# A change to a kernel

A Trainium2 kernel in Tile. Each change is traced through the code before it is run; then its result is given, and at the end why.

## The inputs

From the reference program:

~~~python
D_MODEL = 1024
BATCH = 1
SEQ = 1024
DEPTH = 1
DEC_BATCH = 8
DEC_SEQ = 8
PAST_LEN = 8192
PAGE_SIZE = 128
D_MIX = D_MODEL
POOL_WIDTH = D_MIX // 2
POOL_WINDOWS = (2, 4, 8, 16)
POOL_GROUPS = len(POOL_WINDOWS)
POOL_GROUP_DIM = POOL_WIDTH // POOL_GROUPS
POOL_BUF = max(POOL_WINDOWS) - 1
GLA_WIDTH = D_MIX - POOL_WIDTH
GLA_HEADS = 4
GLA_DV = GLA_WIDTH // GLA_HEADS
GLA_DK = GLA_DV // 2
GLA_KEY_WIDTH = GLA_HEADS * GLA_DK
GLA_RANK = 16
GLA_TAU = 16.0
GLA_CHUNK = 64
LN_EPS = 1e-5
RMS_EPS = 1e-6
DEEPNORM_ALPHA = (2.0 * DEPTH) ** 0.25
DEEPNORM_BETA = (8.0 * DEPTH) ** -0.25
SPLITS = (POOL_WIDTH, POOL_WIDTH, GLA_KEY_WIDTH, GLA_KEY_WIDTH, GLA_WIDTH, GLA_WIDTH, GLA_RANK)
D_IN = sum(SPLITS)
SPLIT_IDX = [int(i) for i in np.cumsum(SPLITS)[:-1]]
kernel_name = "hybrid_pool_gla_deepnorm_step"
_first_inputs = setup_inputs
_narrow_inputs = setup_inputs
~~~

The reference program's inputs, by name, type and shape:

~~~text
x_prompt: float32 [1, 1024, 1024]
x_sample: float32 [8, 8, 1024]
state_pool: float32 [1, 8, 15, 512]
state_gla: float32 [1, 8, 4, 64, 128]
w_in: float32 [1, 1024, 2576]
w_pool_map: float32 [1, 4, 128, 128]
pool_scale: float32 [1, 512]
w_gla_a2: float32 [1, 16, 256]
b_gla_a: float32 [1, 256]
gla_norm_g: float32 [1, 512]
w_out: float32 [1, 1024, 1024]
ln_g: float32 [1, 1024]
ln_b: float32 [1, 1024]
~~~

## The kernel

This version passes the check below. Parts that the changes do not touch are left out, as marked.

~~~python
from contextlib import ExitStack
import concourse.bass as bass
import concourse.tile as tile
from concourse import mybir
from concourse._compat import with_exitstack
F32 = mybir.dt.float32
FR = mybir.dt.float32r
I32 = mybir.dt.int32
ALU = mybir.AluOpType
AF = mybir.ActivationFunctionType
AX = mybir.AxisListType
PSUM = bass.MemoryType.PSUM
D = 1024
NP = 1024
NS = 64
NT = NP + NS
CH = [(0, 384), (384, 384), (768, 320)]
NB = 8
HIST = 15
SEG = 8
ALPHA = 2.0 ** 0.25
LN_EPS = 1e-5
RMS_EPS = 1e-6
TAU = 16.0
LIMIT = 60.0
EXT2 = HIST + 256 + NB * (HIST + SEG)
EXP_LN = "natural_log_exp_and_others"
def chunk_of(tok):
    for i, (o, n) in enumerate(CH):
        if o <= tok < o + n:
            return i, tok - o
    raise ValueError(tok)
class Body:
    def __init__(self, tc, io, flag, safe):
        self.tc, self.nc, self.io, self.flag, self.safe = tc, tc.nc, io, flag, safe
        self.u = "s" if safe else "f"
        self.slot, self.due = 0, []
    def pool(self, name, bufs=1, side="left", space=None):
        kw = {"space": space} if space is not None else {"side": side}
        cm = self.tc.tile_pool(name=f"{name}{self.u}", bufs=bufs, **kw)
        p = cm.__enter__()
        self.cms[name] = cm
        return p
    def close(self, name):
        self.cms.pop(name).__exit__(None, None, None)
    def split(self, hi, lo, raw, on_hi=None, on_lo=None):
        if on_hi is None:
            self.nc.scalar.activation(hi.bitcast(FR), raw, AF.Copy)
        else:
            on_hi.tensor_copy(hi.bitcast(FR), raw)
        (on_lo or self.nc.vector).tensor_tensor(lo.bitcast(FR), raw, hi, op=ALU.subtract)
    def mm3(self, ps, ahi, alo, bhi, blo, first, last):
        nc = self.nc
        nc.tensor.matmul(ps, ahi.bitcast(FR), bhi.bitcast(FR), start=first, stop=False)
        nc.tensor.matmul(ps, ahi.bitcast(FR), blo.bitcast(FR), start=False, stop=False)
        nc.tensor.matmul(ps, alo.bitcast(FR), bhi.bitcast(FR), start=False, stop=last)
    def mm2(self, ps, both, bhi, blo, first, last):
        nc = self.nc
        one = lambda st, sp: nc.tensor.matmul(ps, both.bitcast(FR), bhi.bitcast(FR), start=st, stop=sp)
        if first:
            one(True, False)
        nc.tensor.matmul(ps[:64], both[:, :64].bitcast(FR), blo.bitcast(FR), start=False, stop=False)
        if not first:
            one(False, last)
    def later(self, delay, fn):
        self.due.append((self.slot + delay, fn))
    def tick(self, upto=None):
        lim = self.slot if upto is None else upto
        run = [d for d in self.due if d[0] <= lim]
        self.due = [d for d in self.due if d[0] > lim]
        for _, fn in sorted(run, key=lambda d: d[0]):
            fn()
        self.slot += 1
    def emit(self):
        self.cms = {}
        tc, nc, io, safe = self.tc, self.nc, self.io, self.safe
# ... lines 77 to 84 left out
        ident = const.tile([128, 128], F32, name="ident")
        mask = const.tile([128, 128], F32, name="mask")
        smask = const.tile([NS, NS], F32, name="smask")
        bmask = const.tile([NS, NB], F32, name="bmask")
        wmap = const.tile([128, 2, 4, 128], F32, name="wmap")
        hist = const.tile([128, 4, NB, HIST], F32, name="hist")
        corr = const.tile([128, 4, 16], F32, name="corr")
        vecs = const.tile([128, 10], F32, name="vecs")
        wa2 = const.tile([48, 256], F32, name="wa2")
        eps = const.tile([128, 2], F32, name="eps")
        dec = const.tile([128, 2, 16], F32, name="dec")
        self.kt8 = const.tile([NS, 256], F32, name="kt8")
        npool = const.tile([128, 4, 9, HIST], F32, name="npool")
# ... lines 98 to 100 left out
        self.ones = const.tile([128, 128], F32, name="ones")
        ones = self.ones
        if safe:
            self.B = self.pool("bs").tile([128, 2, NT], F32, name="Bs")
        ep = self.pool("ep", 1)
        et = self.pool("et", 2)
        wmr = ep.tile([128, 4, 128], F32, name="wmr")
        onesf = ep.tile([128, 128], F32, name="onesf")
        wa2r = ep.tile([48, 256], F32, name="wa2r")
        wa2t = ep.tile([48, 2, 256], F32, name="wa2t")
        sel = ep.tile([48, 2], F32, name="sel")
        wvp = self.pool("wv", 1, "right")
        xt = [xp.tile([128, 8, 2 * CH[i][1] + (NS if i == 2 else 0)], F32, tag=f"xc{i}", name=f"xc{i}")
# ... lines 114 to 116 left out
        wv = [wvp.tile([128, 2, 8, 264], F32, name=f"wv{i}") for i in range(2)]
        raws = {}
        def load_piece(what, i, k0, step, *more):
            both = []
            for w, j, kk in ((what, i, k0),) + more:
                pool, tag = (rawp, "raw") if w == "v" and (j, kk) != (1, 0) else (hlp, "hl")
                n = 264 if w == "v" else CH[j][1]
                raws[w, j, kk] = pool.tile([128, 4, n], F32, tag=tag, name=tag)
                both.append((raws[w, j, kk], io["wv"][j] if w == "v" else io[f"xt{j}"], kk))
            for k in range(0, 4, step):
                for t, src, kk in both:
                    nc.sync.dma_start(t[:, k:k + step], src[:, kk + k:kk + k + step])
        def split_piece(what, i, k0, step, *more):
            for k in range(0, 4, step):
                for w, j, kk in ((what, i, k0),) + more:
                    hi, lo = (wv[j][:, 0], wv[j][:, 1]) if w == "v" else (xt_hi[j], xt_lo[j])
                    ks = slice(kk + k, kk + k + step)
                    self.split(hi[:, ks], lo[:, ks], raws[w, j, kk][:, k:k + step])
                    if (w, j) == ("x", 2):
                        nc.vector.tensor_copy(xt[2][:, ks, 320:384].bitcast(FR), lo[:, ks, 256:])
            for key in ((what, i, k0),) + more:
                raws.pop(key)
# ... lines 139 to 141 left out
        rst = ep.tile([128, 384], F32, name="rst")
        rst2 = ep.tile([128, 320], F32, name="rst2")
# ... lines 144 to 146 left out
        warm = et.tile([128, 512], F32, tag="ab", name="warm")
        nc.gpsimd.memset(warm, 0.0)
        psw = psg.tile([128, 512], F32, tag="g", name="psw")
# ... lines 150 to 155 left out
        def load_w(i):
            if i < 16:
                t = rawp.tile([128, 8, 128], F32, tag="raw", name="raw")
                nc.sync.dma_start(t, io["wm"][base[order[i][0]] + order[i][1]])
            else:
                t = rawp.tile([128, 1024], F32, tag="raw", name="raw")
                nc.sync.dma_start(t, io["w_out"][i - 16])
            raws["w", i] = t
        def split_w(i):
            t = hlp.tile([128, 2, 8, 128] if i < 16 else [128, 2, 1024], F32, tag="hl", name="hl")
            self.split(t[:, 0], t[:, 1], raws.pop(("w", i)), on_lo=nc.gpsimd if i < 16 else None)
            wt[i] = t
        self.v = {}
        fat = {}
        EQ = EK = None
        if not safe:
            EQ = ep.tile([128, 2, NT], F32, name="EQ")
            EK = ep.tile([128, 2, NT], F32, name="EK")
        tiles = [(0, 0, 128), (0, 128, 128), (0, 256, 128), (1, 0, 128), (1, 128, 128), (1, 256, 128),
                 (2, 0, 128), (2, 128, 128), (2, 256, 64)]
        def v_mm(ps, t, half, k):
            c, o, n = tiles[t]
            if n == 128:
                self.mm3(ps[:, :264], xt_hi[c][:, k, o:o + n], xt_lo[c][:, k, o:o + n],
                         wv[half][:, 0, k], wv[half][:, 1, k], k == 0, k == 7)
            else:
                self.mm2(ps[:, :264], xt[c][:, k, o:o + 2 * n], wv[half][:, 0, k], wv[half][:, 1, k], k == 0, k == 7)
        def v_group(t, half, ps=None):
            c, o, n = tiles[t]
            if ps is None:
                ps = psp.tile([128, 512], F32, tag="p", name="psv")
                for k in range(8):
                    v_mm(ps, t, half, k)
            if half == 0:
                self.v[t] = vmp.tile([128, 4, 128], F32, tag="vm", name="vm")
                fat[t] = et.tile([128, 3, 16], F32, tag="fa", bufs=4, name="fa")
            src, cs = ps[:n], slice(8 * half, 8 * half + 8)
            if n < 128:
                src = et.tile([128, 384], F32, tag="ab", name="vs")[:n]
# ... lines 195 to 200 left out
        def g_steps(c):
            o, n = CH[c]
            st = {}
            def s1():
                ps = psg.tile([48, 512], F32, tag="g", name="psfa")
                for t in range(3 * c, 3 * c + 3):
                    _, to, tn = tiles[t]
                    nc.tensor.transpose(ps[:, to:to + tn], fat[t][:tn].rearrange("t a r -> t (a r)"), ident[:tn, :tn])
                st["fa"] = et.tile([48, 384], F32, tag="faT", name="faT")
                nc.vector.tensor_copy(st["fa"][:, :n].bitcast(FR), ps[:, :n])
            def s2(p):
                ps = psg.tile([128, 512], F32, tag="g", name="psgl")
                nc.tensor.matmul(ps[:, :n], wa2[:, p * 128:(p + 1) * 128].bitcast(FR), st["fa"][:, :n].bitcast(FR),
                                 start=True, stop=True)
                ab = et.tile([128, 384], F32, tag="ab", name="ab")
                mn = et.tile([128, 384], F32, tag="mn", name="mn")
                bb = et.tile([128, 384], F32, tag="bb", name="bb")
                b = self.bias[:, p:p + 1]
                nc.scalar.activation(ab[:, :n], ps[:, :n], AF.Abs, bias=b)
                nc.vector.tensor_scalar(mn[:, :n], ps[:, :n], b, 0.0, op0=ALU.add, op1=ALU.min)
                nc.scalar.activation(ab[:, :n], ab[:, :n], AF.Exp, scale=-1.0)
                nc.scalar.activation(ab[:, :n], ab[:, :n], AF.Ln, bias=1.0)
                nc.vector.tensor_tensor(mn[:, :n], mn[:, :n], ab[:, :n], op=ALU.subtract)
                dst = self.B[:, p, o:o + n] if safe else bb[:, :n]
                nc.vector.tensor_tensor_scan(dst, (rst if c < 2 else rst2)[:, :n], mn[:, :n], 0.0,
                                             op0=ALU.mult, op1=ALU.add)
                if not safe:
                    nc.vector.tensor_scalar(dst, dst, -LIMIT * TAU, None, op0=ALU.max)
                st[p] = dst
            def s2e(p):
                dst = st[p]
                if not safe:
                    nc.scalar.activation(EQ[:, p, o:o + n], dst, AF.Exp, scale=1.0 / TAU)
                    nc.scalar.activation(EK[:, p, o:o + n], dst, AF.Exp, scale=-1.0 / TAU)
            def s3():
                for i in range(3):
                    if c < 2:
# ... lines 238 to 262 left out
        for half in range(2):
            for t in range(3):
                ps0[half, t] = psg.tile([128, 512], F32, tag="g", name="psv")
# ... lines 266 to 275 left out
        later = {
            (0, 1, 2): [("s", "x", 2, 0), ("w", 1)],
            (1, 0, 0): [("lr",)],
            (1, 0, 1): [("s", "x", 2, 4)],
            (2, 1, 0): [("sw", 0), ("w", 2)],
        }
        def low_rank_weight():
            self.split(wa2t[:, 0], wa2t[:, 1], wa2r, on_hi=nc.vector)
            nc.vector.tensor_scalar(wa2t[:, 1], wa2t[:, 1], sel[:, 0:1], None, op0=ALU.mult)
            nc.vector.scalar_tensor_tensor(wa2.bitcast(FR), wa2t[:, 0], sel[:, 1:2], wa2t[:, 1],
                                           op0=ALU.mult, op1=ALU.add)
# ... lines 287 to 289 left out
        for c in range(3):
            for half in range(2):
                for i, t in enumerate(range(3 * c, 3 * c + 3)):
                    if (c, half) != (0, 0):
                        v_group(t, half, ps0.get((half, t)))
                    for op in later.get((c, half, i), ()):
                        if op[0] == "lr":
                            low_rank_weight()
# ... lines 298 to 306 left out
            for d, fn in zip((1, 3, 4, 5, 6, 7) if c < 2 else (0, 1, 2, 1, 2, 3), g_steps(c)):
                self.later(d, fn)
        self.close("wv")
        if not safe:
            self.later(6, self.emit_flag)
            self.later(8, self.emit_flag2)
        kq = self.pool("kq", 1, "right")
        self.K = kq.tile([128, 2, NT], F32, name="K")
        self.Q = kq.tile([128, 2, NT], F32, name="Q")
        self.poolst = {}
        def group(i, c):
            chain = None
            kind, m = order[i]
            o, n = CH[c]
            ps = psp.tile([128, 512], F32, tag="p", name="psm")
            for k in range(8):
                self.mm3(ps[:, :n], wt[i][:, 0, k], wt[i][:, 1, k], xt_hi[c][:, k], xt_lo[c][:, k], k == 0, k == 7)
            src = ps[:, :n]
            if kind == "k":
                if safe:
                    nc.vector.tensor_copy(self.K[:, m, o:o + n], src)
                else:
                    nc.vector.tensor_tensor(self.K[:, m, o:o + n], src, EK[:, m, o:o + n], op=ALU.mult)
            elif kind == "q":
                if safe:
                    nc.vector.tensor_scalar(self.Q[:, m, o:o + n], src, 0.125, None, op0=ALU.mult)
                else:
                    nc.vector.scalar_tensor_tensor(self.Q[:, m, o:o + n], src, 0.125, EQ[:, m, o:o + n],
# ... lines 335 to 337 left out
            elif kind == "gp":
                sg = self.sgp.tile([128, 384], F32, tag="sg", name="sg")
# ... lines 340 to 342 left out
            else:
                sg = self.sgp.tile([128, 384], F32, tag="sg", name="sg")
# ... lines 345 to 350 left out
            self.tick()
            if chain is not None:
                chain()
            if c == 0:
                split_w(i + 1)
                load_w(i + 3)
            if c == 1 and i == 15:
                self.transition()
        for i in range(4):
            for c in range(3):
                group(i, c)
        self.split(wmap[:, 0], wmap[:, 1], wmr)
        nc.scalar.activation(ones.bitcast(FR), onesf, AF.Copy)
        self.close("et")
        self.close("ep")
        pmp = self.pool("pm", 1)
        self.sgp = self.pool("sg", 1 if safe else 2)
        self.pmix = pmp.tile([128, 4, NT], F32, name="pmix")
        self.glp = self.pool("gl", 1)
        self.ptp = self.pool("pt", 2, "right")
        self.S = None
        for c in range(9):
            steps = self.gla_steps(c)
            at = [2 * c, 2 * c + 1, 2 * c + 3] if c < 8 else [11, 16, 17, 19]
            for w, step in zip(at, steps):
                self.later(w, step)
        wo, wraw, mixt, xres = {}, {}, {}, {}
        def load_wo(k):
            if k < 6:
                t = lnp.tile([128, D], F32, tag="hh", bufs=3, name="wr")
            else:
                t = rawp.tile([128, D], F32, tag="raw", name="wr")
            nc.sync.dma_start(t, io["w_out"][k])
            wraw[k] = t
        def split_wo(k):
            if k in (3, 6):
                wo["t"] = xp.tile([128, 3 if k == 3 else 2, 2, 1024], F32, tag=f"xc{k // 6}", name="wo")
            wo[k] = wo["t"][:, k % 3]
            self.split(wo[k][:, 0], wo[k][:, 1], wraw.pop(k))
        def load_res(t):
            n = tiles[t][2]
            xres[t] = lnp.tile([128, D], F32, tag="xr", bufs=2, name="xr")
            nc.sync.dma_start(xres[t][:n], io["x"][t * 128:t * 128 + n])
        def split_mix(t):
            n = tiles[t][2]
            m = lnp.tile([128, 8, 2, n], F32, tag="mx", bufs=1 if self.safe else 2, name="mx")
            for h, src in ((0, self.pmix[:, :, t * 128:t * 128 + n]), (1, self.v[t][:, :, :n])):
                hi, lo = m[:, 4 * h:4 * h + 4, 0], m[:, 4 * h:4 * h + 4, 1]
                nc.scalar.activation(hi.bitcast(FR), src, AF.Copy)
                nc.vector.tensor_tensor(lo.bitcast(FR), src, hi, op=ALU.subtract)
            mixt[t] = m
        def transition():
            split_mix(0)
            split_w(17)
        self.transition = transition
        for i in range(4, 16):
            if i == 14:
                assert not self.due
                nc.gpsimd.dma_start(io["o_npool"], npool)
                for name in ["gl", "pt", "kq"]:
                    self.close(name)
                lnp = self.pool("ln", 1)
                lng = lnp.tile([128, 2, D], F32, name="lng")
                nc.gpsimd.dma_start(lng[:, 0], io["ln_g"].partition_broadcast(128))
                nc.gpsimd.dma_start(lng[:, 1], io["ln_b"].partition_broadcast(128))
                load_res(0)
                load_res(1)
# ... lines 418 to 427 left out
        def out_tile(t):
            n = tiles[t][2]
            m = mixt.pop(t)
            ps = [psp.tile([128, 512], F32, tag="p", name="pso0"), psg.tile([128, 512], F32, tag="g", name="pso1")]
            pieces = [(0, 0, 512), (1, 512, 512)] if t != TAIL else [(0, 0, 512), (1, 512, 256), (2, 768, 256)]
            if t == TAIL:
                ps.append(psg.tile([128, 512], F32, tag="g", name="pso2"))
            loop = [(k, q) for k in range(8) for q in pieces]
            if t > 0:
                loop.sort(key=lambda kq: kq[1])
            for k, (h, o, wd) in loop:
                if True:
                    w = wo[k][:, :, o:o + wd]
                    if n == 128:
                        self.mm3(ps[h][:, :wd], m[:, k, 0], m[:, k, 1], w[:, 0], w[:, 1], k == 0, k == 7)
                    else:
                        self.mm2(ps[h], m[:, k].rearrange("p a t -> p (a t)"), w[:, 0], w[:, 1], k == 0, k == 7)
            if t == TAIL:
                rest = [(p, q, self.sample_state_mm(p, q)) for p, q in LAST_STATES]
            hh = lnp.tile([128, D], F32, tag="hh", bufs=3, name="hh")
            x = xres.pop(t)
            st = lnp.tile([128, 4, 6], F32, tag="st", bufs=2, name="st")
            if n < 128:
                lo = lnp.tile([NS, D], F32, name="lores")
# ... lines 452 to 455 left out
            for h, o, wd in pieces:
                s = slice(o, o + wd)
                nc.vector.scalar_tensor_tensor(hh[:n, s], x[:n, s], ALPHA if n == 128 else 1.0, ps[h][:n, :wd],
                                               op0=ALU.mult, op1=ALU.add)
                for j in range(s.start, s.stop, pieces[-1][2]):
                    nc.vector.bn_stats(st[:n, ns], hh[:n, j:j + pieces[-1][2]])
                    ns += 1
            mv = lnp.tile([128, 4], F32, tag="mv", bufs=2, name="mv")
# ... lines 464 to 484 left out
        for j, t in enumerate(OUT_ORDER):
# ... lines 486 to 492 left out
            if j == 6:
                for p in range(2):
                    for q in range(2):
                        if (p, q) not in LAST_STATES:
                            self.sample_state_out(p, q, self.sample_state_mm(p, q))()
        for name in ["ln", "sg", "pm"]:
            self.close(name)
        if safe:
            self.close("bs")
        for name in ["vm", "raw", "hl", "const", "xc", "psg", "psp"]:
            self.close(name)
    def sample_state_prep(self):
        nc = self.nc
        t = self.xp.tile([128, 2, 2048], F32, tag="xc2", name="s1")
        self.s1 = t[:, 0].rearrange("k (p b v) -> k p b v", p=2, b=NB)
        self.km = t[:NS, 1].rearrange("k (b c) -> k b c", b=NB)
        nc.sync.dma_start(self.s1, self.io["s0"])
        nc.gpsimd.tensor_tensor(self.km, self.kt8.unsqueeze(1).broadcast_to([NS, NB, 256]),
                                self.bmask.unsqueeze(2).broadcast_to([NS, NB, 256]), op=ALU.mult)
        for p in range(2):
            nc.gpsimd.tensor_tensor(self.s1[:, p], self.s1[:, p],
                                    self.dec[:, p, 8:16].unsqueeze(2).broadcast_to([128, NB, 128]), op=ALU.mult)
    def sample_state_mm(self, p, q):
        nc = self.nc
        pp = self.psg.tile([128, 512], F32, tag="g", name="pss")
        for b in range(4):
            for h in range(2):
                hd = 2 * p + h
                nc.tensor.matmul(pp[64 * h:64 * h + 64, b * 128:(b + 1) * 128],
                                 self.km[:, 4 * q + b, hd * 64:(hd + 1) * 64], self.v8[:NS, hd],
                                 start=True, stop=True)
        return pp
    def sample_state_out(self, p, q, pp, pool=False):
        nc = self.nc
        sv = self.s1[:, p, 4 * q:4 * q + 4]
        if pool:
            sc = self.hlp.tile([128, 512], F32, tag="hl", name="sc")
            nc.scalar.activation(sc, pp, AF.Copy)
            pp = sc
        (nc.gpsimd if pool else nc.vector).tensor_tensor(sv, sv, pp.rearrange("k (b v) -> k b v", b=4), op=ALU.add)
        return lambda: nc.sync.dma_start(self.io["o_ss"][:, p, 4 * q:4 * q + 4], sv)
    def emit_flag(self):
        nc = self.nc
        mn = self.flag.tile([128, 1], F32, name="mn1")
        nc.vector.tensor_reduce(mn, self.dec, axis=AX.XY, op=ALU.min)
        self.mn = mn
    def emit_flag2(self):
        nc, mn = self.nc, self.mn
        ps = self.psg.tile([1, 512], F32, tag="g", name="psfl")
        nc.tensor.transpose(ps[:, :128], mn, self.ident)
        m2 = self.flag.tile([1, 2], F32, name="m2")
        nc.vector.tensor_reduce(m2[:, 0:1], ps[:, :128], axis=AX.X, op=ALU.min)
        nc.vector.tensor_scalar(m2[:, 1:2], m2[:, 0:1], FLAG_MIN, None, op0=ALU.is_lt)
        self.flag_i = self.flag.tile([1, 1], I32, name="flag_i")
        nc.vector.tensor_copy(self.flag_i, m2[:, 1:2])
    def pool_steps(self, g, c, src):
        nc, pt = self.nc, self.ptp
        o, n = CH[c]
        w = 2 ** (g + 1)
        width = HIST + n if c < 2 else EXT2
        ue = pt.tile([128, EXT2], F32, tag="ue", bufs=2, name="ue")
        np_ = n if c < 2 else 256
        prev = self.poolst.get(g)
        if prev is None:
            nc.gpsimd.memset(ue[:, :HIST], 0.0)
        else:
            nc.vector.tensor_copy(ue[:, :HIST], prev[:, 384:384 + HIST])
        self.poolst[g] = ue
        nc.scalar.activation(ue[:, HIST:HIST + np_], src[:, :np_], AF.Copy)
        segs = None
        if c == 2:
            segs = ue[:, HIST + 256:].rearrange("p (b s) -> p b s", b=NB)
            nc.scalar.activation(segs[:, :, HIST:], src[:, np_:].rearrange("p (b s) -> p b s", b=NB), AF.Copy)
            nc.gpsimd.tensor_copy(segs[:, :, :HIST], self.hist[:, g])
            nc.gpsimd.tensor_copy(self.npool[:, g, 0], ue[:, 256:256 + HIST])
            nc.gpsimd.tensor_copy(self.npool[:, g, 1:], segs[:, :, SEG:])
        def chain():
            cur = ue
            for s in range(g + 1):
                d = 2 ** s
                nxt = pt.tile([128, EXT2], F32, tag="ws", bufs=2, name="ws")
                lo = 2 * d - 1
                nc.vector.tensor_tensor(nxt[:, lo:width], cur[:, lo:width], cur[:, lo - d:width - d], op=ALU.add)
                cur = nxt
            if c == 0:
                nc.vector.tensor_tensor(cur[:, HIST:HIST + 16], cur[:, HIST:HIST + 16], self.corr[:, g], op=ALU.mult)
            hl = pt.tile([128, 2, 384], F32, tag="pdhl", bufs=1 if self.safe else 2, name="pdhl")
            pd = pt.tile([128, 384], F32, tag="pd", bufs=1, name="pd")
            nc.vector.scalar_tensor_tensor(pd[:, :np_], cur[:, HIST:HIST + np_], 1.0 / w, ue[:, HIST:HIST + np_],
                                           op0=ALU.mult, op1=ALU.subtract)
            if c == 2:
                cs = cur[:, HIST + 256:EXT2].rearrange("p (b s) -> p b s", b=NB)
                nc.vector.scalar_tensor_tensor(pd[:, np_:n].rearrange("p (b s) -> p b s", b=NB), cs[:, :, HIST:],
                                               1.0 / w, segs[:, :, HIST:], op0=ALU.mult, op1=ALU.subtract)
            self.split(hl[:, 0, :n], hl[:, 1, :n], pd[:, :n], on_hi=nc.vector)
            def step():
                ps = self.psg.tile([128, 512], F32, tag="g", name="psmap")
                self.mm3(ps[:, :n], self.wmap[:, 0, g], self.wmap[:, 1, g], hl[:, 0, :n], hl[:, 1, :n], True, True)
                nc.scalar.activation(self.pmix[:, g, o:o + n], ps[:, :n], AF.Copy, scale=self.scale[:, g:g + 1])
            self.later(1, step)
        return chain
    def gla_steps(self, c):
        nc, gl = self.nc, self.glp
        sample = c == 8
        t0, n = (128 * c, 128) if not sample else (NP, NS)
        K, Q = self.K[:, :, t0:t0 + n], self.Q[:, :, t0:t0 + n]
        msk = self.smask if sample else self.mask
        st = {}
        rows = [slice(0, 64), slice(64, 128)]
        def g_tile(name):
            return self.psg.tile([128, 512], F32, tag="g", name=name)
        def s0():
            st["s0"] = self.hlp.tile([128, 2, NB, 128], F32, tag="hl", name="s0")
            nc.sync.dma_start(st["s0"], self.io["s0"])
            if not self.safe:
                kd = gl.tile([128, 2, n], F32, name="kd")
                for p in range(2):
                    nc.vector.tensor_tensor(kd[:, p].rearrange("k (b s) -> k b s", b=NB),
                                            K[:, p].rearrange("k (b s) -> k b s", b=NB),
                                            self.dec[:, p, 8:16].unsqueeze(2).broadcast_to([128, NB, SEG]), op=ALU.mult)
                st["kd"] = kd
        def s1():
            Kst, Qi = K, Q
            am = gl.tile([128, 4, 128], F32, tag="am", bufs=1 if self.safe else 2, name="am")
            st["am"] = am
            if self.safe:
                Kst, Qi = self.safe_scores(c, am, t0, n, sample)
            st["Qi"] = Qi
            if sample and not self.safe:
                Kst = st["kd"]
            pk = g_tile("pskt")
            pa = [pk[:, 256:], None]
            for p in range(2):
                nc.tensor.transpose(pk[:n, p * 128:(p + 1) * 128], Kst[:, p], self.ident)
            if not self.safe:
                pa[1] = g_tile("psa1")
                for h in range(4):
                    r, p = rows[h % 2], h // 2
                    nc.tensor.matmul(pa[h % 2][:n, p * n:(p + 1) * n], K[r, p], Q[r, p], start=True, stop=True)
            kt = self.kt8 if sample else gl.tile([128, 256], F32, tag="kt", bufs=1 if self.safe else 2, name="kt")
            nc.scalar.activation(kt[:n], pk[:n, :256], AF.Copy)
            st["kt"] = kt
            if not self.safe:
                for e in range(2):
                    nc.vector.tensor_tensor(am[:n, e::2, :n], pa[e][:n, :2 * n].rearrange("s (p t) -> s p t", p=2),
                                            msk[:n, :n].unsqueeze(1).broadcast_to([n, 2, n]), op=ALU.mult)
            if sample:
                qb = gl.tile([128, 2, NB, 2, SEG], F32, name="qb")
                nc.gpsimd.memset(qb, 0.0)
                for p in range(2):
                    for h in range(2):
                        nc.vector.tensor_copy(qb[rows[h], p, :, h, :],
                                              Qi[rows[h], p].rearrange("k (b s) -> k b s", b=NB))
                st["qb"] = qb
        def s2():
            v, am, kt = self.v[c], st["am"], st["kt"]
            if not sample:
                pp = g_tile("psp_")
                for h in range(4):
                    p = h // 2
                    nc.tensor.matmul(pp[rows[h % 2], p * 128:(p + 1) * 128], kt[:, h * 64:(h + 1) * 64], v[:, h],
                                     start=True, stop=True)
                po = [pp[:, 256:], g_tile("pso1")]
                for h in range(4):
                    p, r = h // 2, rows[h % 2]
                    dst = po[h % 2][:, p * 128:(p + 1) * 128]
                    if c > 0:
                        nc.tensor.matmul(dst, self.S[r, p], st["Qi"][r, p], start=True, stop=False)
                    nc.tensor.matmul(dst, v[:, h], am[:, h], start=c == 0, stop=True)
                sn = self.S if self.safe and c > 0 else gl.tile([128, 2, 128], F32, tag="S", bufs=1 if self.safe else 2, name="S")
                ppv = pp[:, :256].rearrange("k (p v) -> k p v", p=2)
                db = self.dec[:, :, c:c + 1].broadcast_to([128, 2, 128])
                if c == 0:
                    if self.safe:
                        nc.vector.tensor_copy(sn, ppv)
                    else:
                        nc.vector.tensor_tensor(sn, ppv, db, op=ALU.mult)
                elif self.safe:
                    nc.vector.tensor_tensor(sn, self.S, db, op=ALU.mult)
                    nc.vector.tensor_tensor(sn, sn, ppv, op=ALU.add)
                else:
                    nc.vector.tensor_tensor(sn, ppv, self.S, op=ALU.add)
                    nc.vector.tensor_tensor(sn, sn, db, op=ALU.mult)
                self.S = sn
                if c == 7:
                    nc.gpsimd.dma_start(self.io["o_sp"], sn)
            else:
                po = g_tile("pso_")
                pov = po[:, :256].rearrange("v (p b h s) -> v p b h s", p=2, b=NB, h=2)
                for p in range(2):
                    for b in range(NB):
                        o = p * 128 + b * 16
                        nc.tensor.matmul(po[:, o:o + 16], st["s0"][:, p, b],
                                         st["qb"][:, p, b].rearrange("k h s -> k (h s)"),
                                         start=p == 0 and b == 0, stop=False)
                for h in range(4):
                    nc.tensor.matmul(pov[:, h // 2, :, h % 2], v[:n, h],
                                     am[:n, h, :n].rearrange("s (b t) -> s b t", b=NB), start=False, stop=h == 3)
            st["po"] = po
            nn = 4 * n
            hl = gl.tile([128, 2, 512], F32, tag="sqhl", bufs=1, name="sqhl")
            sq = gl.tile([128, 512], F32, tag="sq", bufs=1, name="sq")
            if sample:
                nc.scalar.activation(sq[:, :nn], po[:, :nn], AF.Square)
            else:
                for e in range(2):
                    nc.scalar.activation(sq[:, e * 256:(e + 1) * 256], po[e][:, :256], AF.Square)
            self.split(hl[:, 0, :nn], hl[:, 1, :nn], sq[:, :nn])
            st["hl"] = hl
        def s3():
            nn = 4 * n
            hl, po = st["hl"], st["po"]
            pm = g_tile("psms")
            for i in range(2):
                nc.tensor.matmul(pm[:, :nn], self.ones.bitcast(FR), hl[:, i, :nn].bitcast(FR), start=i == 0, stop=i == 1)
            rs = gl.tile([128, 512], F32, tag="rs", bufs=1, name="rs")
            nc.scalar.preload_act_table_set(EXP_LN)
            nc.scalar.activation(rs[:, :nn], pm[:, :nn], AF.Ln, bias=self.eps[:, 0:1])
            nc.scalar.activation(rs[:, :nn], rs[:, :nn], AF.Exp, scale=-0.5)
            if sample:
                self.v8 = self.v[c]
            page = self.vmp.tile([128, 4, 128], F32, tag="vm", name="vm")
            if not sample:
                for e in range(2):
                    nc.vector.tensor_tensor(page[:, e::2], po[e][:, :256].rearrange("v (p t) -> v p t", p=2),
                                            rs[:, e * 256:(e + 1) * 256].rearrange("v (p t) -> v p t", p=2),
                                            op=ALU.mult)
            else:
                for h in range(4):
                    pov = po[:, :256].rearrange("v (p b h s) -> v p b h s", p=2, b=NB, h=2)
                    rsv = rs[:, :256].rearrange("v (p b h s) -> v p b h s", p=2, b=NB, h=2)
                    nc.vector.tensor_tensor(page[:, h, :n].rearrange("v (b s) -> v b s", b=NB),
                                            pov[:, h // 2, :, h % 2], rsv[:, h // 2, :, h % 2], op=ALU.mult)
            self.v[c] = page
        if sample:
            return [s0, s1, s2, s3]
        return [s1, s2, s3]
    def safe_scores(self, c, am, t0, n, sample):
        nc, gl = self.nc, self.glp
        B = self.B[:, :, t0:t0 + n]
        K, Q = self.K[:, :, t0:t0 + n], self.Q[:, :, t0:t0 + n]
        seg = SEG if sample else n
        rows = [slice(0, 64), slice(64, 128)]
        shape = [128, 2, 128]
        def blk(ap, w):
            return ap.rearrange("k p (b s) -> k p b s", s=w)
        def t_(nm):
            return gl.tile(shape, F32, tag=nm, name=nm)[:, :, :n]
        ql, kl = t_("ql"), t_("kl")
        dd = ql
        tmp = gl.tile([128, 4, 128], F32, tag="rs", name="lt")
        lev, first, h = 0, True, seg // 2
        while True:
            if h >= 1:
                w = 2 * h
                r = blk(B, w)[:, :, :, h - 1:h]
                for p in range(2):
                    nc.vector.tensor_tensor(blk(dd, w)[:, p], blk(B, w)[:, p],
                                            r[:, p].broadcast_to([128, n // w, w]), op=ALU.subtract)
                nc.vector.tensor_scalar(kl, dd, 0.0, None, op0=ALU.max)
                nc.vector.tensor_scalar(ql, dd, 0.0, None, op0=ALU.min)
                nc.scalar.activation(ql, ql, AF.Exp, scale=1.0 / TAU)
                nc.vector.tensor_tensor(ql, ql, Q, op=ALU.mult)
                nc.scalar.activation(kl, kl, AF.Exp, scale=-1.0 / TAU)
                nc.vector.tensor_tensor(kl, kl, K, op=ALU.mult)
                q_, k_ = ql, kl
            else:
                q_, k_ = Q, K
            pa = [self.psg.tile([128, 512], F32, tag="g", name=f"psl{e}") for e in range(2)]
            for hd in range(4):
                rr, p = rows[hd % 2], hd // 2
                nc.tensor.matmul(pa[hd % 2][:n, p * n:(p + 1) * n], k_[rr, p], q_[rr, p], start=True, stop=True)
            ml = gl.tile([128, 128], F32, tag="lv", bufs=1, name="lv")
            nc.gpsimd.dma_start(ml, self.io["lvs" if sample else "lvp"][:, lev])
            mb = ml[:n, :n].unsqueeze(1).broadcast_to([n, 2, n])
            dst = am if first else tmp
            for e in range(2):
                nc.vector.tensor_tensor(dst[:n, e::2, :n], pa[e][:n, :2 * n].rearrange("s (p t) -> s p t", p=2), mb,
                                        op=ALU.mult)
            if not first:
                nc.vector.tensor_tensor(am[:n, :, :n], am[:n, :, :n], tmp[:n, :, :n], op=ALU.add)
            first = False
            lev += 1
            if h < 1:
                break
            h //= 2
        qi, ks = t_("ql"), t_("kl")
        nc.scalar.activation(qi, B, AF.Exp, scale=1.0 / TAU)
        nc.vector.tensor_tensor(qi, qi, Q, op=ALU.mult)
        for p in range(2):
            e = blk(B, seg)[:, p, :, seg - 1:seg].broadcast_to([128, n // seg, seg])
            nc.vector.tensor_tensor(blk(ks, seg)[:, p], e, blk(B, seg)[:, p], op=ALU.subtract)
        nc.scalar.activation(ks, ks, AF.Exp, scale=1.0 / TAU)
        nc.vector.tensor_tensor(ks, ks, K, op=ALU.mult)
        return ks, qi
OUT_ORDER = [0, 1, 2, 3, 4, 5, 6, 8, 7]
TAIL = 7
LAST_STATES = ((1, 0), (1, 1))
FLAG_MIN = 1.3e-24
@with_exitstack
def layer_kernel(ctx: ExitStack, tc: tile.TileContext, io):
    nc = tc.nc
    flag = ctx.enter_context(tc.tile_pool(name="flag", bufs=1))
    fast = Body(tc, io, flag, False)
    with tc.manual_schedule():
        fast.emit()
    v = nc.values_load(fast.flag_i[0:1, 0:1], min_val=0, max_val=1)
    with tc.If(v == 1):
        Body(tc, io, flag, True).emit()
_OUTS = {"o_y": (NT, D), "o_npool": (128, 4, 9, HIST), "o_sp": (128, 2, 128), "o_ss": (128, 2, NB, 128)}
def _lay_out(x_prompt, x_sample, state_pool, state_gla, w_in, w_pool_map, pool_scale, w_gla_a2, b_gla_a,
             gla_norm_g, w_out, ln_g, ln_b):
    import numpy as np
    def arr(a):
        return np.asarray(a)
    x = np.concatenate([arr(x_prompt)[0], arr(x_sample).reshape(NS, D)], axis=0)
    ins = {"x": x}
    for i, (o, n) in enumerate(CH):
        ins[f"xt{i}"] = x[o:o + n].T.reshape(8, 128, n).transpose(1, 0, 2)
    w = arr(w_in)[0]
    cols = lambda a, b: w[:, a:b].reshape(8, 128, b - a).transpose(1, 0, 2)
    ins["wm"] = np.stack([cols(128 * m, 128 * (m + 1)) for m in range(12)]
                         + [cols(2048 + 128 * m, 2048 + 128 * (m + 1)) for m in range(4)])
    ins["wv"] = np.stack([np.concatenate([cols(1536 + 256 * i, 1792 + 256 * i), cols(2560 + 8 * i, 2568 + 8 * i)], axis=2)
                          for i in range(2)])
    ins["w_out"] = arr(w_out)[0].reshape(8, 128, D)
    ins["w_map"] = arr(w_pool_map)[0].transpose(1, 0, 2)
    ins["w_a2"] = np.tile(arr(w_gla_a2)[0], (3, 1))
    ins["sel"] = np.repeat([[0, 1], [1, 0], [0, 1]], 16, axis=0)
    ins["vecs"] = np.concatenate([arr(pool_scale)[0].reshape(4, 128).T, arr(gla_norm_g)[0].reshape(4, 128).T,
                                  arr(b_gla_a)[0].reshape(2, 128).T], axis=1)
    ins["ln_g"] = arr(ln_g)[0]
    ins["ln_b"] = arr(ln_b)[0]
    ins["hist"] = arr(state_pool)[0].reshape(NB, HIST, 4, 128).transpose(3, 2, 0, 1)
    ins["s0"] = arr(state_gla)[0].reshape(NB, 2, 2, 64, 128).transpose(2, 3, 1, 0, 4).reshape(128, 2, NB, 128)
    ids = np.arange(128)
    ins["ident"] = np.eye(128)
    ins["ones"] = np.full((128, 128), 1.0 / 128)
    ins["mask"] = ids[:, None] <= ids[None, :]
    sid = np.arange(NS)
    same = sid[:, None] // SEG == sid[None, :] // SEG
    ins["smask"] = (sid[:, None] <= sid[None, :]) & same
    ins["bmask"] = sid[:, None] // SEG == np.arange(NB)[None, :]
    corr = np.ones((4, 16))
    for g in range(4):
        for j in range(16):
            corr[g, j] = 2 ** (g + 1) / min(j + 1, 2 ** (g + 1))
    ins["corr"] = np.broadcast_to(corr, (128, 4, 16))
    rst = np.arange(384) % 128 != 0
    rst2 = np.concatenate([np.arange(256) % 128 != 0, np.arange(NS) % SEG != 0])
    ins["rst"] = np.broadcast_to(rst, (128, 384))
    ins["rst2"] = np.broadcast_to(rst2, (128, 320))
    for nm, seg, size in (("lvp", 128, 128), ("lvs", SEG, NS)):
        m = np.zeros((128, 8, 128))
        i = np.arange(size)
        lev, h = 0, seg // 2
        while h >= 1:
            b = i // (2 * h)
            up = i % (2 * h) >= h
            m[:size, lev, :size] = (b[:, None] == b[None, :]) & ~up[:, None] & up[None, :]
            lev, h = lev + 1, h // 2
        m[:size, lev, :size] = np.eye(size)
        ins[nm] = m
    return {k: np.ascontiguousarray(a, dtype=np.float32) for k, a in ins.items()}
def _build(nc, ins):
    io = {k: nc.dram_tensor(k + "_dram", a.shape, F32, kind="ExternalInput").ap() for k, a in ins.items()}
    for k, s in _OUTS.items():
        io[k] = nc.dram_tensor(k + "_dram", s, F32, kind="ExternalOutput").ap()
    with tile.TileContext(nc) as tc:
        layer_kernel(tc, io)
    return {k + "_dram": a for k, a in ins.items()}
def _collect(res):
    import numpy as np
    y = res["o_y_dram"]
    npool = res["o_npool_dram"].transpose(2, 3, 1, 0).reshape(9, HIST, 512)
    sp = res["o_sp_dram"].reshape(2, 64, 2, 128).transpose(2, 0, 1, 3).reshape(1, 1, 4, 64, 128)
    ss = res["o_ss_dram"].reshape(2, 64, 2, NB, 128).transpose(3, 2, 0, 1, 4).reshape(1, NB, 4, 64, 128)
    out = (y[:NP].reshape(1, NP, D), y[NP:].reshape(NB, SEG, D), npool[:1].reshape(1, 1, HIST, 512), sp,
           npool[1:].reshape(1, NB, HIST, 512), ss)
    return tuple(np.ascontiguousarray(a) for a in out)
def kernel(**inputs):
    import concourse.bacc as bacc
    from concourse.bass_utils import run_bass_kernel_spmd
    nc = bacc.Bacc("TRN2", target_bir_lowering=False, num_devices=1)
    arrays = _build(nc, _lay_out(**inputs))
    r = run_bass_kernel_spmd(nc, [arrays], core_ids=[0])
    return _collect(r.results[0])
~~~

## The check

Each version is built for the chip and then run in the instruction-level simulator with its race detector on. The run must end, and the outputs must be finite and agree with the reference within bounds. A version can fail by a data race, a semaphore race, a deadlock, NaN or inf, wrong values, a read of memory that it has not written, or a refusal by the build. The simulator fills memory that was never written with NaN and refuses most reads of bytes that still belong to an earlier tile. Tile gives a tile its slot at its first write; tiles of one tag take their slots in the order in which the code first writes them, while other ready work may be reordered; a deadlock over slots is found when the kernel is built.

## Change 1, to the kernel above

~~~diff
--- before.py
+++ after.py
@@ -369,11 +369,19 @@
         self.glp = self.pool("gl", 1)
         self.ptp = self.pool("pt", 2, "right")
         self.S = None
+        if not safe:
+            self.qbd = [self.glp.tile([128, 2, 2, 2, 128], F32, name=f"qbd{i}") for i in range(2)]
+            for t in self.qbd:
+                nc.gpsimd.memset(t, 0.0)
+            self.khl = {}
+            self.gla_operands(0)
         for c in range(9):
             steps = self.gla_steps(c)
-            at = [2 * c, 2 * c + 1, 2 * c + 3] if c < 8 else [11, 16, 17, 19]
+            at = [2 * c, 2 * c + 1, 2 * c + 3] if c < 8 else AT8
             for w, step in zip(at, steps):
                 self.later(w, step)
+            if not safe and c < 7:
+                self.later(2 * c, lambda c=c: self.gla_operands(c + 1))
         wo, wraw, mixt, xres = {}, {}, {}, {}
         def load_wo(k):
             if k < 6:
@@ -577,7 +585,7 @@
             if c == 0:
                 nc.vector.tensor_tensor(cur[:, HIST:HIST + 16], cur[:, HIST:HIST + 16], self.corr[:, g], op=ALU.mult)
             hl = pt.tile([128, 2, 384], F32, tag="pdhl", bufs=1 if self.safe else 2, name="pdhl")
-            pd = pt.tile([128, 384], F32, tag="pd", bufs=1, name="pd")
+            pd = pt.tile([128, EXT2], F32, tag="ws", bufs=2, name="pd")
             nc.vector.scalar_tensor_tensor(pd[:, :np_], cur[:, HIST:HIST + np_], 1.0 / w, ue[:, HIST:HIST + np_],
                                            op0=ALU.mult, op1=ALU.subtract)
             if c == 2:
@@ -591,6 +599,20 @@
                 nc.scalar.activation(self.pmix[:, g, o:o + n], ps[:, :n], AF.Copy, scale=self.scale[:, g:g + 1])
             self.later(1, step)
         return chain
+    def gla_operands(self, c):
+        nc = self.nc
+        K, Q, qbd = self.K[:, :, 128 * c:128 * c + 128], self.Q[:, :, 128 * c:128 * c + 128], self.qbd[c % 2]
+        khl = self.glp.tile([128, 2, 2, 128], F32, tag="khl", bufs=1, name="khl")
+        eng = nc.vector if c == 0 else nc.gpsimd
+        self.split(khl[:, 0], khl[:, 1], K, on_lo=eng)
+        for h in range(2):
+            r = slice(64 * h, 64 * h + 64)
+            self.split(qbd[r, 0, :, h], qbd[r, 1, :, h], Q[r], on_lo=eng)
+        self.khl[c] = khl
+    def pair_products(self, ps, c, ahl, p, last):
+        q = self.qbd[c % 2]
+        one = lambda i: q[:, i, p].rearrange("k h t -> k (h t)")
+        self.mm3(ps, ahl[:, 0, p], ahl[:, 1, p], one(0), one(1), True, last)
     def gla_steps(self, c):
         nc, gl = self.nc, self.glp
         sample = c == 8
@@ -599,13 +621,16 @@
         msk = self.smask if sample else self.mask
         st = {}
         rows = [slice(0, 64), slice(64, 128)]
+        paired = not sample and not self.safe
+        two = lambda e: slice(2 * e, 2 * e + 2) if paired else slice(e, None, 2)
         def g_tile(name):
             return self.psg.tile([128, 512], F32, tag="g", name=name)
         def s0():
             st["s0"] = self.hlp.tile([128, 2, NB, 128], F32, tag="hl", name="s0")
             nc.sync.dma_start(st["s0"], self.io["s0"])
+        def s0k():
             if not self.safe:
-                kd = gl.tile([128, 2, n], F32, name="kd")
+                kd = gl.tile([128, 2, n], F32, tag="khl", bufs=1, name="kd")
                 for p in range(2):
                     nc.vector.tensor_tensor(kd[:, p].rearrange("k (b s) -> k b s", b=NB),
                                             K[:, p].rearrange("k (b s) -> k b s", b=NB),
@@ -613,7 +638,7 @@
                 st["kd"] = kd
         def s1():
             Kst, Qi = K, Q
-            am = gl.tile([128, 4, 128], F32, tag="am", bufs=1 if self.safe else 2, name="am")
+            am = gl.tile([128, 4, 128], F32, tag="am", bufs=1, name="am")
             st["am"] = am
             if self.safe:
                 Kst, Qi = self.safe_scores(c, am, t0, n, sample)
@@ -626,24 +651,34 @@
                 nc.tensor.transpose(pk[:n, p * 128:(p + 1) * 128], Kst[:, p], self.ident)
             if not self.safe:
                 pa[1] = g_tile("psa1")
-                for h in range(4):
+                for p in range(2 if paired else 0):
+                    self.pair_products(pa[p][:, :256], c, self.khl[c], p, True)
+                for h in range(0 if paired else 4):
                     r, p = rows[h % 2], h // 2
                     nc.tensor.matmul(pa[h % 2][:n, p * n:(p + 1) * n], K[r, p], Q[r, p], start=True, stop=True)
-            kt = self.kt8 if sample else gl.tile([128, 256], F32, tag="kt", bufs=1 if self.safe else 2, name="kt")
+            kt = self.kt8 if sample else gl.tile([128, 256], F32, tag="kt", bufs=1, name="kt")
             nc.scalar.activation(kt[:n], pk[:n, :256], AF.Copy)
             st["kt"] = kt
             if not self.safe:
                 for e in range(2):
-                    nc.vector.tensor_tensor(am[:n, e::2, :n], pa[e][:n, :2 * n].rearrange("s (p t) -> s p t", p=2),
+                    nc.vector.tensor_tensor(am[:n, two(e), :n], pa[e][:n, :2 * n].rearrange("s (p t) -> s p t", p=2),
                                             msk[:n, :n].unsqueeze(1).broadcast_to([n, 2, n]), op=ALU.mult)
             if sample:
-                qb = gl.tile([128, 2, NB, 2, SEG], F32, name="qb")
+                qb = gl.tile([128, 2, NB, 2, SEG], F32, tag="shl", bufs=1, name="qb")
                 nc.gpsimd.memset(qb, 0.0)
                 for p in range(2):
                     for h in range(2):
                         nc.vector.tensor_copy(qb[rows[h], p, :, h, :],
                                               Qi[rows[h], p].rearrange("k (b s) -> k b s", b=NB))
                 st["qb"] = qb
+        def sample_inter(p):
+            if p == 0:
+                st["po"] = g_tile("pso_")
+            for b in range(NB):
+                o = p * 128 + b * 16
+                nc.tensor.matmul(st["po"][:, o:o + 16], st["s0"][:, p, b],
+                                 st["qb"][:, p, b].rearrange("k h s -> k (h s)"),
+                                 start=p == 0 and b == 0, stop=False)
         def s2():
             v, am, kt = self.v[c], st["am"], st["kt"]
             if not sample:
@@ -653,12 +688,15 @@
                     nc.tensor.matmul(pp[rows[h % 2], p * 128:(p + 1) * 128], kt[:, h * 64:(h + 1) * 64], v[:, h],
                                      start=True, stop=True)
                 po = [pp[:, 256:], g_tile("pso1")]
+                for p in range(2 if paired and c > 0 else 0):
+                    self.pair_products(po[p][:, :256], c, self.shl, p, False)
                 for h in range(4):
                     p, r = h // 2, rows[h % 2]
-                    dst = po[h % 2][:, p * 128:(p + 1) * 128]
-                    if c > 0:
+                    e, i = (p, h % 2) if paired else (h % 2, p)
+                    dst = po[e][:, i * 128:(i + 1) * 128]
+                    if c > 0 and not paired:
                         nc.tensor.matmul(dst, self.S[r, p], st["Qi"][r, p], start=True, stop=False)
-                    nc.tensor.matmul(dst, v[:, h], am[:, h], start=c == 0, stop=True)
+                    nc.tensor.matmul(dst, v[:, h], am[:, h], start=c == 0, stop=c == 0 or not paired or h % 2 == 1)
                 sn = self.S if self.safe and c > 0 else gl.tile([128, 2, 128], F32, tag="S", bufs=1 if self.safe else 2, name="S")
                 ppv = pp[:, :256].rearrange("k (p v) -> k p v", p=2)
                 db = self.dec[:, :, c:c + 1].broadcast_to([128, 2, 128])
@@ -674,24 +712,22 @@
                     nc.vector.tensor_tensor(sn, ppv, self.S, op=ALU.add)
                     nc.vector.tensor_tensor(sn, sn, db, op=ALU.mult)
                 self.S = sn
+                if paired and c < 7:
+                    self.shl = gl.tile([128, 2, 2, 128], F32, tag="shl", bufs=1, name="shl")
+                    self.split(self.shl[:, 0], self.shl[:, 1], sn)
                 if c == 7:
                     nc.gpsimd.dma_start(self.io["o_sp"], sn)
             else:
-                po = g_tile("pso_")
+                sample_inter(1)
+                po = st["po"]
                 pov = po[:, :256].rearrange("v (p b h s) -> v p b h s", p=2, b=NB, h=2)
-                for p in range(2):
-                    for b in range(NB):
-                        o = p * 128 + b * 16
-                        nc.tensor.matmul(po[:, o:o + 16], st["s0"][:, p, b],
-                                         st["qb"][:, p, b].rearrange("k h s -> k (h s)"),
-                                         start=p == 0 and b == 0, stop=False)
                 for h in range(4):
                     nc.tensor.matmul(pov[:, h // 2, :, h % 2], v[:n, h],
                                      am[:n, h, :n].rearrange("s (b t) -> s b t", b=NB), start=False, stop=h == 3)
             st["po"] = po
             nn = 4 * n
             hl = gl.tile([128, 2, 512], F32, tag="sqhl", bufs=1, name="sqhl")
-            sq = gl.tile([128, 512], F32, tag="sq", bufs=1, name="sq")
+            sq = gl.tile([128, 512], F32, tag="rs", bufs=1, name="sq")
             if sample:
                 nc.scalar.activation(sq[:, :nn], po[:, :nn], AF.Square)
             else:
@@ -714,7 +750,7 @@
             page = self.vmp.tile([128, 4, 128], F32, tag="vm", name="vm")
             if not sample:
                 for e in range(2):
-                    nc.vector.tensor_tensor(page[:, e::2], po[e][:, :256].rearrange("v (p t) -> v p t", p=2),
+                    nc.vector.tensor_tensor(page[:, two(e)], po[e][:, :256].rearrange("v (p t) -> v p t", p=2),
                                             rs[:, e * 256:(e + 1) * 256].rearrange("v (p t) -> v p t", p=2),
                                             op=ALU.mult)
             else:
@@ -725,7 +761,7 @@
                                             pov[:, h // 2, :, h % 2], rsv[:, h // 2, :, h % 2], op=ALU.mult)
             self.v[c] = page
         if sample:
-            return [s0, s1, s2, s3]
+            return [s0, s0k, s1, lambda: sample_inter(0), s2, s3]
         return [s1, s2, s3]
     def safe_scores(self, c, am, t0, n, sample):
         nc, gl = self.nc, self.glp
@@ -787,6 +823,7 @@
         return ks, qi
 OUT_ORDER = [0, 1, 2, 3, 4, 5, 6, 8, 7]
 TAIL = 7
+AT8 = [11, 15, 18, 20, 22, 24]
 LAST_STATES = ((1, 0), (1, 1))
 FLAG_MIN = 1.3e-24
 @with_exitstack
~~~

### Trace

1. Hunks in order.
- emit: two `qbd` tiles in "gl" (fast only), zeroed on gpsimd; `gla_operands(0)` called; the sample steps go to `AT8`; `gla_operands(c + 1)` queued at slot 2c.
- pool_steps: `pd` moves from tag "pd" to "ws" (bufs 2), in "pt".
- New `gla_operands` and `pair_products`: tags "khl", `qbd`, FR operands.
- gla_steps: `paired`, `two`; `s0` is split into `s0` and `s0k`; `kd` goes to "khl"; `am` and `kt` go to one buffer; paired scores; `qb` goes to "shl"; `sample_inter` comes out of `s2`.
- s2: paired inter product, new `shl`, `sq` under "rs". s3: page indexing by `two`.
- Six sample steps, and the constant `AT8`.

2. Do the steps all run before `assert not self.due` at i == 14? Groups i = 4..13 give 30 ticks, relative slots 0..29. The last entry is 24, run in group (12, 0). There are six entries for six steps. Pool steps add delay 1. The added entries do not trip the assert.

3. Which order do the queued steps take? `tick` sorts stably by slot. At slot 0: `s1(0)`, then `gla_operands(1)`. At slot 6: `s1(3)`, then `gla_operands(4)`. At slot 12: `s1(6)`, then operands(7). At slot 14: `s1(7)`. At 15: `s2(7)`, then `s0k`. So each "khl" tile is read by its `s1` before the next one is written: khl0 is read at 0 and replaced at 0; khl3 is read at 6; khl7 is read at 14; `kd` follows at 15 and is read by `s1(8)` at 18. A single buffer forms no cycle, since the PE reads precede the writer's instructions in code order.

4. Is `qbd[c % 2]` overwritten too early? operands(c+1) at slot 2c rewrites the buffer of c-1, whose last readers are the matmuls of `s2(c - 1)` at 2c-1, earlier in code. Tile tracks that write after read. Operands(7) writes `qbd[1]` at 12; `s2(5)` read it at 11. Who writes every byte before the first read? The memset covers both tiles, and the splits rewrite only `qbd[r, i, :, h]`, the diagonal blocks. Off-diagonal zeros survive.

5. Shapes in `gla_operands`. `qbd[r, 0, :, h]` is [64, 2, 128], as is `Q[r]`. `khl[:, 0]` is [128, 2, 128], as is K. For h = 1 both SBUF inputs of the subtraction start at partition 64, the same quadrant. Gpsimd sees SBUF only. K and Q come from groups i = 0..3 (`group` is partly left out), which precede the call, as `s1` already needed.

6. Scores: `pair_products(pa[p][:, :256], c, self.khl[c], p, True)`. Stationary K of pair p is [128, 128] over (head, key); moving is [128, 256] as (h, t). The zero blocks separate heads, so columns h·128 hold head 2p+h. `two(e)` is 0:2 or 2:4, matching `am[:, 2p + h]`. `pa[0] = pk[:, 256:]` has exactly 256 columns. Three products hi·hi, hi·lo, lo·hi accumulate after one start. That start clears the bits of the bank holding the transposes, but the Trainium skill's PSUM page says bits are cleared, not data, and nothing adds onto the transposes later.

7. s2. For c = 1: `pp` is written by four single matmuls, then the pair starts in `po[0]` (same bank, columns 256:512) and `po[1]`. All four `v[:, h], am[:, h]` matmuls have `start=False`. Is a later start able to clear an open group? Both pair starts precede the h loop, and the pair for p = 1 is in another bank, so h = 0..3 all add. For c = 0 each matmul starts and is complete alone. `e, i = (p, h % 2)` puts head 2p+h at `po[p]` columns h·128, the pair's layout. Stop is set only on the odd head; the PSUM page says `last_mm` has no effect on hardware, so there columns 0:128 need no separate stop.

8. State: `self.split(self.shl[:, 0], self.shl[:, 1], sn)` runs after `sn` has its decay, the same tile previously read as `self.S`. At c = 1 `shl` comes from c = 0; at c = 4 from c = 3; at c = 7 from c = 6, and none is made at 7. One buffer: `s2(c)` reads the old tile before writing the new. `qb` takes the slot at 18, after the last read at 15. Values agree with the old formula.

9. Does `sq` under "rs" cross `rs`? `s2(c)` writes and reads `sq` at 2c+1; at 2c+3 `s3(c)`, queued earlier, uses `rs`, then `s2(c + 1)` writes `sq`. In the safe body, `lt` is used up inside `s1`. For the sample, 22 and 24. No tile of the tag outlives the next one's write.

10. `am`, `kt` with one buffer: am(c) is written at 2c, read at 2c+1, am(c+1) written at 2c+2; the sample's at 18 follows 15. `pd` under "ws": for g = 0 the tag holds `cur` and `pd`, two slots. For g = 3 the third intermediate is dead once the fourth exists, so `pd` finds a slot.

11. Sample: `sample_inter(0)` at 20 takes `pso_` and starts; `sample_inter(1)` at 22 begins with `start=False`, on columns whose bits are clear, and overwrites. The bank stays one tile from 20 to 24. `qb` was written at 18, `s0` loaded from 11.

12. `st["s0"]` now holds an "hl" slot from 11 to 22 instead of 17. Writes of the tag in between are w9 (slot 12), w10 (15), w11 (18), w12 (21). Could w11 be given s0's slot and wait on `s2` at 22, which follows group 11 on the PE? The slot allocator takes from a free pool, and w9 was last read at 17, before w11's write at 18. w10 is free after 20, before w12. So no forced cycle with two rotating weight slots; the number of bufs is in left-out lines.

13. Space in "gl": added 8192 + 2048 + 2048 = 12288 bytes; removed am 2048, kt 1024, sq 2048, kd 512, qb 1024, in all 6656. Net +5632, less 1536 for `pd` in "pt": +4096. Pool bufs are left out, so the total cannot be formed. The safe body gains nothing.

14. Operand legality: are the qbd zeros acceptable as FR? `nc.gpsimd.memset(t, 0.0)` writes as F32, while every other printed FR operand is written through `.bitcast(FR)`. Zero is unchanged by rounding, so values hold. Whether the builder demands an FR producer is something the Trainium skill does not say; it remains a risk, not a finding.

15. Page: `page[:, two(e)]` takes heads 2e, 2e+1 from `po[e]`, and `sq` and `rs` use e·256 likewise. Safe keeps `e::2` throughout, with `paired` false.

16. Weighing: no certain fault. The riskiest new access is the rewrite of `qbd` two chunks later; `self.later(2 * c, lambda c=c: self.gla_operands(c + 1))` places it after the readers of `s2(c - 1)`. What remains is a build refusal over space or the memset operand, and a slot cycle over "hl". The forecast is a pass.

Verdict before the run: it passes the check (chance of passing: 69 in 100).

### Result

The version passed the check.

## Why change 1 passed

A near version was refused by the build:

~~~text
AssertionError: memset: ap has dtype dt.float32r, which MEMSET cannot write (the compiler back end fails NEFF generation with NCC_IXCG864, an ISA check); memset a float32 bitcast of the access pattern instead, ap.bitcast(dt.float32), which fills it with the constant's float32 bits (a float32r matmul truncates the low 12 mantissa bits of whatever the tile holds)
  line 909, in kernel: arrays = _build(nc, _lay_out(**inputs))
  line 894, in _build: layer_kernel(tc, io)
  line 830, in layer_kernel: fast.emit()
  line 375, in emit: nc.gpsimd.memset(t.bitcast(FR), 0.0)
~~~

From that version to this one (the hunks that bear on the fault; 12 others are left out):

~~~diff
--- before.py
+++ after.py
@@ -373,14 +373,14 @@
             self.qbd = [self.glp.tile([128, 2, 2, 2, 128], F32, name=f"qbd{i}") for i in range(2)]
             for t in self.qbd:
-                nc.gpsimd.memset(t.bitcast(FR), 0.0)
+                nc.gpsimd.memset(t, 0.0)
             self.khl = {}
             self.gla_operands(0)
         for c in range(9):
             steps = self.gla_steps(c)
-            at = [2 * c, 2 * c + 1, 2 * c + 3] if c < 8 else [11, 16, 17, 19]
+            at = [2 * c, 2 * c + 1, 2 * c + 3] if c < 8 else AT8
             for w, step in zip(at, steps):
                 self.later(w, step)
             if not safe and c < 7:
-                self.later(2 * c + 1, lambda c=c: self.gla_operands(c + 1))
+                self.later(2 * c, lambda c=c: self.gla_operands(c + 1))
         wo, wraw, mixt, xres = {}, {}, {}, {}
         def load_wo(k):
~~~

The easiest place to break was the zero fill of `qbd`. These zeros form the off-diagonal blocks that keep two heads apart in `pair_products`, and `mm3` later reads them through `.bitcast(FR)`. The passing line is `nc.gpsimd.memset(t, 0.0)`, on the F32 tile.

The near version had `nc.gpsimd.memset(t.bitcast(FR), 0.0)`, and its message names that line: MEMSET cannot write dt.float32r (NCC_IXCG864). The deciding rule comes from the message. It advises a float32 access pattern and adds that a float32r matmul truncates the low 12 mantissa bits of whatever the tile holds, so a zero stays zero. This build accepted the F32 fill under the FR matmul.

The remaining safety is in the code. `gla_operands` rewrites only the diagonal blocks `qbd[r, 0, :, h]` and `qbd[r, 1, :, h]`, so the zeros last. At slot 2c it runs after `s1(c)`, which has read `khl`, and after `s2(c - 1)` at 2c-1, which read the same `qbd` buffer. The near version stopped at the memset, so its other differences, such as the call at `2 * c + 1`, were not run.

On a chip. No chip run of this version is shown, and a pass in the simulator leaves that open.

The trace in hindsight. The pass rests mainly on steps 3, 4, 7 and 8: order of the queued steps, reuse of `qbd`, starts in a bank, life of `shl`. Recounting gives the same values: 30 ticks, 12288 - 6656 = 5632 bytes, 4096 after `pd`, and w9 to w12 at slots 12, 15, 18, 21. Step 14 left open whether the F32 memset could feed FR matmuls; the result settles that it can, and the near version shows that the bitcast form is what gets refused. Step 16 ranked the `qbd` rewrite above it. Step 2 rested on the left-out inner loop, step 5 on partly left-out `group`, step 12 on unseen "hl" bufs and step 13 on unseen pool bufs; the build's success settles fit and slots for this version.

To carry over. When a change adds a zero-filled tile that a float32r matmul reads, check that the memset itself writes a float32 access pattern, and that later writes leave the zero blocks alone.
